# A change to a kernel

A Trainium2 kernel in raw Bass. Each change is traced through the code before it is run; then its result is given, and at the end why.

## The inputs

From the reference program:

~~~python
D_MODEL = 1024
BATCH = 1
SEQ = 256
DEPTH = 1
CONV_CH = 512
CONV_WIDTH = 31
N_HEADS = 8
HEAD_DIM = 64
ATTN_W = N_HEADS * HEAD_DIM
MOBA_BLOCK = 256
MOBA_TOPK = 3
Q_CHUNK = 128
N_EXPERTS = 32
TOP_K = 4
D_FF = D_MODEL
SWIGLU_LIMIT = 7.0
SWIGLU_ALPHA = 1.702
MOE_ROWS = 256
N_IN = 2 * CONV_CH + 3 * ATTN_W + 2 * D_MODEL
EPS = 1e-6
kernel_name = "hybrid_conformer_moba_moe_block"
_drawn_inputs = setup_inputs
def setup_inputs(seed: int = 0) -> dict:
    key = jax.random.key(seed)
    ks = jax.random.split(key, 20)
    L, D, C, A, E, F = DEPTH, D_MODEL, CONV_CH, ATTN_W, N_EXPERTS, D_FF
    n = jax.random.normal
    f32 = jnp.float32
    return {
        "x": n(ks[0], (BATCH, SEQ, D), f32),
        "norm1_g": 1.0 + 0.01 * n(ks[1], (L, D), f32),
        "w_in": n(ks[2], (L, D, N_IN), f32) * D ** -0.5,
        "b_gates": 0.01 * n(ks[3], (L, 2 * D), f32),
        "conv_dw": n(ks[4], (L, CONV_WIDTH, C), f32) * CONV_WIDTH ** -0.5,
        "conv_dw_b": 0.01 * n(ks[5], (L, C), f32),
        "conv_ln_g": 1.0 + 0.01 * n(ks[6], (L, C), f32),
        "conv_ln_b": 0.01 * n(ks[7], (L, C), f32),
        "w_conv_out": n(ks[8], (L, C, D), f32) * C ** -0.5,
        "q_norm_g": 1.0 + 0.01 * n(ks[9], (L, HEAD_DIM), f32),
        "k_norm_g": 1.0 + 0.01 * n(ks[10], (L, HEAD_DIM), f32),
        "w_attn_out": n(ks[11], (L, A, D), f32) * A ** -0.5,
        "w_out": n(ks[12], (L, D, D), f32) * D ** -0.5,
        "norm2_g": 1.0 + 0.01 * n(ks[13], (L, D), f32),
        "w_router": n(ks[14], (L, D, E), f32) * D ** -0.5,
        "b_router": 0.01 * n(ks[15], (L, E), f32),
        "w_up_gate": n(ks[16], (L, E, D, 2 * F), f32) * D ** -0.5,
        "b_up_gate": 0.01 * n(ks[17], (L, E, 2 * F), f32),
        "w_down": n(ks[18], (L, E, F, D), f32) * F ** -0.5,
        "b_down": 0.01 * n(ks[19], (L, E, D), f32),
    }
def setup_inputs(seed=0):
    import zlib
    import numpy as np
    out = dict(_drawn_inputs(seed))
    spreads = {}
    factors = {'norm1_g': 2.987,
     'b_gates': 8.0,
     'conv_dw_b': 8.72,
     'conv_ln_g': 68.217,
     'conv_ln_b': 76.35,
     'q_norm_g': 22.674,
     'k_norm_g': 8.0,
     'b_router': 10.332,
     'b_up_gate': 25.768,
     'b_down': 95.153,
     'norm2_g': 12.052}
    for name, (base, spread) in spreads.items():
        noise = np.random.default_rng([zlib.crc32(name.encode()), seed]).standard_normal(out[name].shape)
        drawn = base * np.exp(spread * noise) if base else spread * noise
        out[name] = __import__('jax').numpy.asarray(drawn.astype(out[name].dtype))
    for name, factor in factors.items():
        out[name] = (out[name] * factor).astype(out[name].dtype)
    return out
~~~

## The kernel

This version passes the check below. Parts that the changes do not touch are left out, as marked.

~~~python
import concourse.bass as bass
from concourse import mybir
from contextlib import ExitStack
F32 = mybir.dt.float32
F32R = mybir.dt.float32r
I32 = mybir.dt.int32
U32 = mybir.dt.uint32
ALU = mybir.AluOpType
ACT = mybir.ActivationFunctionType
AX = mybir.AxisListType
P = 128
T = 256
MT = T // P
D = 1024
KD = D // P
CC = 512
KC = CC // P
TAPS = 31
HEADS = 8
HD = 64
E = 32
TOPK = 4
FF = 1024
# ... lines 24 to 26 left out
SLOTS = 64
MAX_TILES = T // SLOTS
ITEMS = TOPK * T // SLOTS + E + 1
T_FIRST, T_EXPERT, T_TILE = 0, E + 1, E + 1 + ITEMS
TABLE = T_TILE + ITEMS
GROUPS = 9
FAR = 1e30
def hybrid_block(nc, x, norm1_g, w_in, b_gates, conv_dw, conv_dw_b, conv_ln_g, conv_ln_b, w_conv_out,
                 q_norm_g, k_norm_g, w_attn_out, w_out, norm2_g, w_router, b_router,
                 w_up_gate, b_up_gate, w_down, b_down, out):
    ctx = ExitStack()
    with ctx:
        def sb(name, shape, dt=F32):
# ... lines 40 to 55 stand in the diff
        gates = tmp(0, 4096, a=16)
# ... lines 57 to 63 stand in the diff
        sq = tmp(8320, 1024, a=KC)
        qn = tmp(9344, 1024, a=MT)
        kn = tmp(10368, 1024, a=MT)
        vv = tmp(11392, 1024, a=MT)
# ... lines 68 to 72 left out
        std_c = tmp(15872, 256)
        prod = sq[:, 0:2, :]
        hx = REG_H[:, :].rearrange("p (m d) -> p m d", m=MT)
        uT = REG_U[:, :].rearrange("p (k t) -> p k t", k=KD)
        mixT = uT
# ... lines 78 to 80 left out
        rows = REG_R[0:46, 512:640]
        dwr = REG_R[0:TAPS, 0:512]
        sc = [REG_R[:, 384 * i:384 * i + 384] for i in range(2)]
# ... lines 84 to 98 left out
        ones = sb("ones", [P, P])
# ... lines 100 to 102 left out
        epst = sb("epst", [P, 1])
        st = sb("st", [P, 24])
        ssqk = sb("ssqk", [P, 2 * MT * HEADS])
        rqk = sb("rqk", [P, 2 * MT * HEADS])
        mx = sb("mx", [P, 2, 2])
        nmx = sb("nmx", [P, 2, 2])
        sm = sb("sm", [P, 2, 2])
        rsm = sb("rsm", [P, 2, 2])
# ... lines 111 to 120 left out
        cum = sb("cum", [1, TABLE], I32)
# ... lines 122 to 129 left out
        g1c, g2c = par[:, 0:8], par[:, 8:16]
        bgc, dwb, lng, lnb = par[:, 16:32], par[:, 32:36], par[:, 36:40], par[:, 40:44]
        qg, kg = par[:, 44:45], par[:, 45:46]
# ... lines 133 to 147 stand in the diff
        ssx, qk_std, rqk_ready = sem("ssx"), sem("qk_std"), sem("rqk_ready")
        a_ready, sg_ready, q_copied, v_copied = [sem(n) for n in ("a_ready", "sg_ready", "q_copied", "v_copied")]
        s_full, s_read, t_full, t_read, o_full, o_read = [sem(n) for n in ("s_full", "s_read", "t_full", "t_read", "o_full", "o_read")]
        nmx_ready, exp_done, rsm_ready, pv_done = [sem(n) for n in ("nmx_ready", "exp_done", "rsm_ready", "pv_done")]
        cv_done, xc_ready, sqr_ready, std_ready, z_ready, sig_ready, cT_ready = [
            sem(n) for n in ("cv_done", "xc_ready", "sqr_ready", "std_ready", "z_ready", "sig_ready", "cT_ready")]
        gates_pre, gates_ready, mix_ready = [sem(n) for n in ("gates_pre", "gates_ready", "mix_ready")]
        ss2, std2, u2_ready, u2T_ready, v0_ready, expg, tab_ready, gTf, gT_ready, cum_ready = [
            sem(n) for n in ("ss2", "std2", "u2_ready", "u2T_ready", "v0_ready", "expg", "tab_ready", "gTf", "gT_ready", "cum_ready")]
        seeded = sem("seeded")
        bias_hi, bias_ready, cnt_ready, tiles_ready, ends_ready, past_ready = [
            sem(n) for n in ("bias_hi", "bias_ready", "cnt_ready", "tiles_ready", "ends_ready", "past_ready")]
        hot_ready, gathered, xt_ready, hotT_full, scattered, hotT_ready = [
            sem(n) for n in ("hot_ready", "gathered", "xt_ready", "hotT_full", "scattered", "hotT_ready")]
        up_done = [sem(f"up_done{c}") for c in range(KD)]
        down_done = [sem(f"down_done{c}") for c in range(4)]
        h_free, clip_ready, sigm_ready, act_ready, actT_full, actT_ready, y_high, y_ready, moe_step = [
            sem(n) for n in ("h_free", "clip_ready", "sigm_ready", "act_ready", "actT_full",
                             "actT_ready", "y_high", "y_ready", "moe_step")]
        out_left, out_right = sem("out_left"), sem("out_right")
        block = ctx.enter_context(nc.Block())
        win = w_in.rearrange("(k p) n -> p k n", p=P)
        stream = [(win[:, :, 512 * i:512 * i + 512], slots[i % 3].rearrange("p (k n) -> p k n", k=KD))
                  for i in range(GROUPS)]
        ATT_W, CONV_W, OUT_W = GROUPS, GROUPS + 1, GROUPS + 2
        stream.append((w_attn_out.rearrange("(k p) n -> p k n", p=P),
                       slots[ATT_W % 3].rearrange("p (k n) -> p k n", k=KC)))
        stream.append((w_conv_out.rearrange("(k p) n -> p k n", p=P),
                       slots[CONV_W % 3].rearrange("p (k n) -> p k n", k=KC)))
        wout = w_out.rearrange("(k p) n -> p k n", p=P)
# ... lines 178 to 190 stand in the diff
        U_TAB = U_LOG + 1
        U_GT = U_TAB + 1
# ... lines 193 to 198 stand in the diff
        def freed(eng, u):
            eng.wait_ge(bank_free[u % 4], u // 4 + 1)
        def used(eng, i):
# ... lines 202 to 208 stand in the diff
                sp.dma_start(down[:, 2 * c:2 * c + 2, :],
                             w_down[e, 2 * c * P:(2 * c + 2) * P, :].rearrange("(r p) n -> p r n", p=P)
                             ).then_inc(down_in[c], 16)
# ... lines 212 to 235 stand in the diff
                    for c in range(KD):
                        sp.wait_ge(up_done[c], first1)
                        sp.dma_start(up[a][:, c, :],
                                     w_up_gate[bass.ds(e, 1), c * P:(c + 1) * P, :].rearrange("e p n -> p (e n)")
                                     ).then_inc(up_in[a][c], 16)
                    for c in range(4):
                        sp.wait_ge(down_done[c], first1)
# ... lines 243 to 252 stand in the diff
                sp.dma_start(out[m * P:(m + 1) * P, :], outs[:, m, :]).then_inc(out_sem, 16)
            sp.wait_ge(out_sem, 16 * MT)
        @block.gpsimd
        def _(pool):
            nc.gpsimd.memset(ones[:], 1.0).then_inc(pool_step, 1)
            nc.gpsimd.memset(epst[:], EPS).then_inc(pool_step, 1)
            pool.wait_ge(pool_step, 2)
            nc.gpsimd.affine_select(out=ident[:], in_=ones[:], compare_op=ALU.is_equal, fill=0.0,
                                    base=0, pattern=[[-1, P]], channel_multiplier=1).then_inc(pool_const, 1)
            nc.gpsimd.affine_select(out=tri[:], in_=ones[:], compare_op=ALU.is_gt, fill=0.0,
                                    base=0, pattern=[[1, P]], channel_multiplier=-1).then_inc(pool_const, 1)
# ... lines 264 to 270 left out
            nc.gpsimd.affine_select(out=dist[:, 0:P], in_=dist[:, 0:P], compare_op=ALU.is_ge, fill=FAR,
                                    base=0, pattern=[[-1, P]], channel_multiplier=1).then_inc(pool_const, 1)
            nc.gpsimd.affine_select(out=dist[:, P:3 * P], in_=dist[:, P:3 * P], compare_op=ALU.is_ge, fill=FAR,
                                    base=P, pattern=[[-1, T]], channel_multiplier=1).then_inc(pool_const, 1)
            nc.gpsimd.memset(hp, 0.0).then_inc(pool_const, 1)
            nc.gpsimd.memset(half_of[:], 0.0).then_inc(pool_step, 1)
            pool.wait_ge(pool_step, 5)
            for q in range(4):
                pool.wait_ge(pool_const, 6 + 2 * q)
                nc.gpsimd.tensor_copy(pick[q * E:(q + 1) * E, :], ident[0:E, 0:E]).then_inc(pool_const, 1)
                c = (q % 2) * SLOTS
# ... lines 282 to 298 stand in the diff
            def step(ins):
# ... lines 300 to 332 stand in the diff
                    full(act, u)
                    nc.scalar.activation(t[:, m, :], bank[u % 4][:], ACT.Identity).then_inc(q_copied, 1)
                    for h in range(HEADS):
                        c = i * 16 + m * 8 + h
                        o = m * 512 + h * HD
                        ins = nc.scalar.activation(junk[:, o:o + HD], bank[u % 4][:, h * HD:(h + 1) * HD],
# ... lines 339 to 360 stand in the diff
                    nc.scalar.activation(s[:, 0:P], s[:, 0:P], ACT.Exp, bias=nmx[:, h % 2, 0:1], scale=HD ** -0.5,
# ... lines 362 to 387 stand in the diff
                step(nc.scalar.activation(junk2, hx[:, m, n * 512:(n + 1) * 512], ACT.Square,
                                          accum_out=st[:, 8 + 2 * m + n:9 + 2 * m + n]))
            for m in range(MT):
                step(nc.scalar.activation(st[:, 12 + m:13 + m], st[:, 8 + 2 * m:9 + 2 * m], ACT.Identity, bias=st[:, 9 + 2 * m:10 + 2 * m]))
            nc.scalar.activation(st[:, 14:16], st[:, 12:14], ACT.Sqrt, bias=epst[:], scale=1.0 / D).then_inc(std2, 1)
            for m in range(MT):
                act.wait_ge(v0_ready, m + 1)
                nc.scalar.activation(gt4[:, m, :], top[:, m, 0:TOPK], ACT.Exp, bias=st[:, 16 + m:17 + m],
                                     accum_out=st[:, 18 + m:19 + m]).then_inc(expg, 1)
# ... lines 397 to 415 left out
        def _(dve):
# ... lines 417 to 421 left out
            def step(ins):
                dve.wait_ge(dve_step, done(ins))
            full(dve, U_PAR)
            step(nc.vector.tensor_copy(par[:], bank[0][:, 0:46]))
            nc.vector.tensor_copy(dwT[:], bank[0][:, 64:64 + KC * TAPS].rearrange("p (c w) -> p c w", c=KC)).then_inc(bank_free[0], 1)
            dve.wait_ge(ssx, 1)
            step(nc.vector.reciprocal(st[:, 4:6], st[:, 2:4]))
            for m in range(MT):
                nc.vector.tensor_scalar(xn[:, m, :], hx[:, m, :], st[:, 4 + m:5 + m], None, ALU.mult).then_inc(xn_ready, 1)
            for m in range(MT):
                for b in range(2):
                    u = U_XT + 2 * m + b
                    full(dve, u)
                    nc.vector.tensor_tensor(uT[:, 4 * b:4 * b + 4, m * P:(m + 1) * P],
# ... lines 436 to 441 stand in the diff
                    freed(dve, u)
                nc.vector.tensor_tensor(hp[:, 2 * b:2 * b + 2, TAPS - 1:], aT[:, 2 * b:2 * b + 2, :],
                                        sq[:, 2 * b:2 * b + 2, :], ALU.mult).then_inc(a_ready, 1)
            dve.wait_ge(a_ready, 2)
            landed = [0] * KC
            for w in range(TAPS):
                for c in range(KC):
# ... lines 449 to 451 left out
                    else:
                        dve.wait_ge(dve_step, landed[c])
                        ins = nc.vector.scalar_tensor_tensor(cv[:, c, :], tap, dwT[:, c, w:w + 1], cv[:, c, :], ALU.mult, ALU.add)
                        if w == TAPS - 1 and c == KC - 1:
# ... lines 456 to 469 stand in the diff
                    slope = 2.0 ** (-8.0 * (h + 1) / HEADS)
                    dve.wait_ge(s_full, h + 1)
                    if h >= 2:
                        dve.wait_ge(t_full, h - 1)
                    nc.vector.scalar_tensor_tensor(s, dist, -slope * HD ** 0.5, S_BANKS[h % 2][:, 0:384],
                                                   ALU.mult, ALU.add).then_inc(s_read, 1)
                    dve.wait_ge(s_read, h + 1)
                    done(nc.vector.reduce_max(mx[:, h % 2, 0:1], s[:, 0:P], AX.X))
# ... lines 478 to 498 stand in the diff
                ins = nc.vector.tensor_scalar(xc[:, c, :], xc[:, c, :], lng[:, c:c + 1], lnb[:, c:c + 1], ALU.mult, ALU.add)
            ins.then_inc(z_ready, 1)
# ... lines 501 to 508 stand in the diff
                if b >= 1:
                    dve.wait_ge(mix_ready, b)
                nc.vector.tensor_tensor(prod, bank[u % 4][:].rearrange("p (a b) -> p a b", a=2),
                                        gates[:, 2 * b:2 * b + 2, :], ALU.mult).then_inc(bank_free[u % 4], 1)
# ... lines 513 to 518 stand in the diff
                full(dve, u)
                hs = hx[:, m, n * 512:(n + 1) * 512]
                nc.vector.tensor_tensor(hs, hs, bank[u % 4][:], ALU.add).then_inc(bank_free[u % 4], 1)
# ... lines 522 to 524 left out
            for m in range(MT):
                nc.vector.tensor_scalar(u2[:, m, :], hx[:, m, :], st[:, 6 + m:7 + m], None, ALU.mult).then_inc(u2_ready, 1)
# ... lines 527 to 603 left out
            with dve.Fori(0, items) as n:
# ... lines 605 to 620 left out
                for half in range(2):
                    r = slice(half * SLOTS, (half + 1) * SLOTS)
                    ins = nc.vector.tensor_tensor(ys[SLOTS:P, half, :], YR[r, :], ys[0:SLOTS, half, :].bitcast(F32), ALU.subtract)
# ... lines 624 to 628 left out
        def _(pe):
            mm = nc.tensor.matmul
            def claim(u):
                if u >= 4:
                    freed(pe, u - 4)
            def product(o, lhs, rhs, n):
                for k in range(n):
# ... lines 636 to 642 stand in the diff
            ins.then_inc(bank_full[0], 1)
            for m in range(MT):
                pe.wait_ge(xn_ready, m + 1)
                for b in range(2):
                    u = U_XT + 2 * m + b
                    claim(u)
                    for j in range(4):
# ... lines 650 to 682 stand in the diff
            def scores(h):
                r, c = head(h)
                if h < 2:
                    pe.wait_ge(qkT_ready, 4)
                else:
                    pe.wait_ge(s_read, h - 1)
                s = S_BANKS[h % 2]
# ... lines 690 to 696 stand in the diff
                    ins = nc.tensor.transpose(T_BANK[:, j * P:(j + 1) * P], sc[h % 2][:, j * P:(j + 1) * P], ident[:])
                ins.then_inc(t_full, 1)
            def attend(h):
                r, c = head(h)
                pe.wait_ge(t_read, h + 1)
                if h % 2 == 0 and h >= 2:
                    pe.wait_ge(o_read, h // 2)
                p = pT[h % 2]
                v = [vv[:, m, h * HD:(h + 1) * HD] for m in range(MT)]
                mm(O_BANK[r, 0:P], v[0], p[:, 0, :], start=True, stop=True)
# ... lines 707 to 766 stand in the diff
                for n in range(2):
                    ins = mm(acc[2 * m + n][:], ident[:], hx[:, m, n * 512:(n + 1) * 512], start=True, stop=False, skip_group_check=True)
            ins.then_inc(seeded, 1)
            for m in range(MT):
                pe.wait_ge(u2_ready, m + 1)
                for b in range(2):
# ... lines 773 to 777 left out
                    ins.then_inc(bank_full[u % 4], 1)
# ... lines 779 to 889 left out
~~~

## The check

Each version is built for the chip and then run in the instruction-level simulator with its race detector on. The run must end, and the outputs must be finite and agree with the reference within bounds. A version can fail by a data race, a semaphore race, a deadlock, NaN or inf, wrong values, a read of memory that it has not written, or a refusal by the build. The simulator fills memory that was never written with NaN and refuses most reads of bytes that still belong to an earlier tile.

## Change 1, to the kernel above

~~~diff
--- before.py
+++ after.py
@@ -40,16 +40,29 @@
             return ctx.enter_context(nc.sbuf_tensor(name, shape, dt))
         def sem(name):
             return ctx.enter_context(nc.semaphore(name))
-        UP_EVEN = sb("up_even", [P, KD * 2 * FF])
+        def sb_placed(name, columns):
+            t = sb(name, [P, columns])
+            return t, nc.sbuf_base - 4 * columns
+        UP_EVEN, EVEN_AT = sb_placed("up_even", KD * 2 * FF)
         UP_ODD = sb("up_odd", [P, KD * 2 * FF])
-        DOWN = sb("down", [P, KD * D])
+        DOWN, DOWN_AT = sb_placed("down", KD * D)
         up = [r[:, :].rearrange("p (k n) -> p k n", k=KD) for r in (UP_EVEN, UP_ODD)]
         down = DOWN[:, :].rearrange("p (k n) -> p k n", k=KD)
         REG_H = sb("reg_h", [P, 2048])
         REG_U = sb("reg_u", [P, 2048])
-        REG_E = sb("reg_e", [P, 4096])
+        REG_E, E_AT = sb_placed("reg_e", 4096)
         REG_R = sb("reg_r", [P, 1152])
         slots = [REG_E[:, :], DOWN[:, 0:4096], DOWN[:, 4096:8192]]
+        def part(name, at, column, n):
+            return nc.alloc_sbuf_tensor_at(name, [P, n], F32R, offset=at + 4 * column)
+        w_lo = [part("w_lo0", E_AT, 0, 4096), part("w_lo1", DOWN_AT, 0, 4096), part("w_lo2", DOWN_AT, 4096, 4096)]
+        w_hi = [part("w_hi0", EVEN_AT, 0, 4096), part("w_hi1", EVEN_AT, 4096, 4096)]
+        u_r = [part(n, EVEN_AT, 8192 + 2048 * i, 2048)[:, :].rearrange("p (k t) -> p k t", k=KD)
+               for i, n in enumerate(("u_hi", "u_lo"))]
+        ao_r = [part(n, EVEN_AT, 12288 + 1024 * i, 1024)[:, :].rearrange("p (k t) -> p k t", k=KC)
+                for i, n in enumerate(("ao_hi", "ao_lo"))]
+        cv_r = [part(n, EVEN_AT, 14336 + 1024 * i, 1024)[:, :].rearrange("p (k t) -> p k t", k=KC)
+                for i, n in enumerate(("cv_hi", "cv_lo"))]
         def tmp(at, n, **kw):
             v = UP_ODD[:, at:at + n]
             return v.rearrange("p (a b) -> p a b", **kw) if kw else v
@@ -57,7 +70,6 @@
         xn = tmp(0, 2048, a=MT)
         junk = tmp(2048, 1024)
         aT = tmp(4096, 1024, a=KC)
-        aoT = tmp(4096, 1024, a=KC)
         hp = tmp(5120, KC * (T + TAPS - 1), a=KC)
         cv = tmp(6272, 1024, a=KC)
         xc = tmp(7296, 1024, a=KC)
@@ -133,15 +145,23 @@
         bank = [ctx.enter_context(nc.psum_tensor(f"bank{i}", [P, 512], F32)) for i in range(8)]
         HG, HL, GA, YB = bank[0:4]
         S_BANKS, T_BANK, O_BANK = bank[4:6], bank[6], bank[7]
+        LN_SUM = O_BANK[:, T:2 * T]
         acc = bank[4:8]
-        x_in, par_in, small_in, bup_in, out_sem = [sem(n) for n in ("x_in", "par_in", "small_in", "bup_in", "out_sem")]
+        par_in, small_in, bup_in, out_sem = [sem(n) for n in ("par_in", "small_in", "bup_in", "out_sem")]
+        x_in = [sem(f"x_in{m}") for m in range(MT)]
         slot_in = [sem(f"slot_in{i}") for i in range(3)]
-        w_used = sem("w_used")
+        g0_in = [sem(f"g0_in{c}") for c in range(4)]
+        w_hi_ready, w_lo_ready = sem("w_hi_ready"), sem("w_lo_ready")
+        u_hi_ready, u_lo_ready = sem("u_hi_ready"), sem("u_lo_ready")
+        mix_hi, mix_lo = sem("mix_hi"), sem("mix_lo")
+        cv_hi, cv_lo, o_hi = sem("cv_hi"), sem("cv_lo"), sem("o_hi")
+        ln_sum, xc_done, std_done, rsm_inv = sem("ln_sum"), sem("xc_done"), sem("std_done"), sem("rsm_inv")
+        conv_gates = sem("conv_gates")
         up_in = [[sem(f"up_in{a}_{c}") for c in range(KD)] for a in range(2)]
         down_in = [sem(f"down_in{c}") for c in range(4)]
         bank_full = [sem(f"bank_full{i}") for i in range(4)]
         bank_free = [sem(f"bank_free{i}") for i in range(4)]
-        pool_const, pool_qk, pool_p = sem("pool_const"), sem("pool_qk"), sem("pool_p")
+        pool_const, qk_scaled, p_scaled = sem("pool_const"), sem("qk_scaled"), sem("p_scaled")
         act_step, dve_step, pool_step = sem("act_step"), sem("dve_step"), sem("pool_step")
         xn_ready, uT_ready = sem("xn_ready"), sem("uT_ready")
         qkT_full, qkT_ready = sem("qkT_full"), sem("qkT_ready")
@@ -178,13 +198,19 @@
         for half in range(2):
             stream.append((wout[:, :, 512 * half:512 * half + 512],
                            slots[(OUT_W + half) % 3].rearrange("p (k n) -> p k n", k=KD)))
+        def w_parts(i):
+            k = stream[i][1].shape[1]
+            return [t[:, :].rearrange("p (k n) -> p k n", k=k) for t in (w_hi[i % 2], w_lo[i % 3])]
+        def half_cols(w, b):
+            n = w.shape[2] // 2
+            return w[:, :, b * n:(b + 1) * n]
+        def arrived(eng, i):
+            eng.wait_ge(slot_in[i % 3], 16 * (i // 3 + (1 if i % 3 else 0)))
         U_PAR = 0
         U_XT = 1
         U_G = U_XT + 4
-        U_MEAN = U_G + 2 * GROUPS
-        U_ATT = U_MEAN + 1
-        U_VAR = U_ATT + 4
-        U_CONV = U_VAR + 1
+        U_ATT = U_G + 2 * GROUPS
+        U_CONV = U_ATT + 4
         U_OUT = U_CONV + 4
         U_U2T = U_OUT + 4
         U_LOG = U_U2T + 4
@@ -193,6 +219,8 @@
         U_ENDS = U_GT + 1
         U_ITEMS = U_ENDS + 1
         USES = U_GT + 1
+        SCORES = 4
+        EXPS = SCORES + 1
         LAST_USE = [U_G + 2 * i + 1 for i in range(GROUPS)] + [U_ATT + 3, U_CONV + 3, U_OUT + 1, U_OUT + 3]
         def full(eng, u):
             eng.wait_ge(bank_full[u % 4], u // 4 + 1)
@@ -202,7 +230,13 @@
             full(eng, LAST_USE[i])
         @block.sync
         def _(sp):
-            sp.dma_start(hx, x.rearrange("(m p) d -> p m d", p=P)).then_inc(x_in, 16)
+            for m in range(MT):
+                sp.dma_start(hx[:, m, :], x[m * P:(m + 1) * P, :]).then_inc(x_in[m], 16)
+            sp.dma_start(dwr, conv_dw).then_inc(par_in, 16)
+            sp.dma_start(rows[16:32, :], b_gates.rearrange("(r c) -> r c", c=P)).then_inc(par_in, 16)
+            for r, src in ((44, q_norm_g), (45, k_norm_g)):
+                sp.dma_start(rows[r:r + 1, :].rearrange("r (h d) -> r h d", h=2),
+                             src.rearrange("(r h d) -> r h d", r=1, h=1).to_broadcast([1, 2, HD])).then_inc(par_in, 16)
             def load_up(par_, c, e):
                 sp.dma_start(up[par_][:, c, :], w_up_gate[e, c * P:(c + 1) * P, :]).then_inc(up_in[par_][c], 16)
             def load_down(c, e):
@@ -212,24 +246,34 @@
             for i, (src, dst) in enumerate(stream):
                 if i >= 3:
                     used(sp, i - 3)
-                sp.dma_start(dst, src).then_inc(slot_in[i % 3], 16)
-                if 3 <= i < 3 + KD:
-                    load_up(0, i - 3, 0)
-            sp.wait_ge(mix_ready, 4)
-            for c in range(KD):
-                load_up(1, c, 1)
+                if i == 0:
+                    for c in range(4):
+                        sp.dma_start(dst[:, 2 * c:2 * c + 2, :], src[:, 2 * c:2 * c + 2, :]).then_inc(g0_in[c], 16)
+                else:
+                    sp.dma_start(dst, src).then_inc(slot_in[i % 3], 16)
+            load_up(0, 6, 0)
             used(sp, CONV_W)
+            load_up(0, 7, 0)
             load_down(0, 0)
             load_down(1, 0)
+            sp.wait_ge(mix_ready, 4)
+            for c in range(4):
+                load_up(1, c, 1)
             used(sp, OUT_W)
+            load_up(0, 2, 0)
+            load_up(0, 3, 0)
             load_down(2, 0)
             load_down(3, 0)
             used(sp, OUT_W + 1)
+            for c in (0, 1, 4, 5):
+                load_up(0, c, 0)
             for q in range(4):
                 sp.dma_start(bup[q * E:(q + 1) * E, :].rearrange("e (g f) -> e g f", g=2),
                              b_up_gate.rearrange("e (g h f) -> e g h f", g=2, h=2)[:, :, q % 2, :]).then_inc(bup_in, 16)
+            for c in range(4, KD):
+                load_up(1, c, 1)
             sp.wait_ge(cum_ready, 1)
-            with sp.Fori(1, E // 2) as pair:
+            with sp.Fori(1, E // 2 - 1) as pair:
                 for a in range(2):
                     e = sp.snap(2 * pair + a)
                     first1 = sp.value_load(cum[0:1, bass.ds(e + (T_FIRST - 1), 1)], min_val=1, max_val=ITEMS - 1)
@@ -243,10 +287,21 @@
                         sp.dma_start(down[:, 2 * c:2 * c + 2, :],
                                      w_down[bass.ds(e - 1, 1), 2 * c * P:(2 * c + 2) * P, :].rearrange(
                                          "e (r p) n -> p (e r) n", p=P)).then_inc(down_in[c], 16)
-            tail = sp.value_load(cum[0:1, T_FIRST + E - 1:T_FIRST + E], min_val=1, max_val=ITEMS - 1)
-            for c in range(4):
-                sp.wait_ge(down_done[c], tail)
-                load_down(c, E - 1)
+            firsts = [sp.value_load(cum[0:1, T_FIRST + e:T_FIRST + e + 1], min_val=1, max_val=ITEMS - 1)
+                      for e in range(E - 3, E)]
+            def last_up(e, first):
+                for c in range(KD):
+                    sp.wait_ge(up_done[c], first)
+                    load_up(e % 2, c, e)
+            def last_down(e, first):
+                for c in range(4):
+                    sp.wait_ge(down_done[c], first)
+                    load_down(c, e)
+            last_up(E - 2, firsts[0])
+            last_down(E - 3, firsts[0])
+            last_down(E - 2, firsts[1])
+            last_up(E - 1, firsts[1])
+            last_down(E - 1, firsts[2])
             for m in range(MT):
                 sp.wait_ge(out_left, m + 1)
                 sp.wait_ge(out_right, m + 1)
@@ -282,17 +337,12 @@
                 pool.wait_ge(pool_const, 7 + 2 * q)
                 nc.gpsimd.memset(half_of[q * E:(q + 1) * E, c:c + SLOTS], 1.0).then_inc(pool_const, 1)
             pool.wait_ge(pool_const, 14)
-            pool.wait_ge(rqk_ready, 1)
-            pool.wait_ge(q_copied, 4)
-            for i, t in enumerate((qn, kn)):
-                v = t.rearrange("p m (h d) -> p (m h) d", d=HD)
-                f = rqk[:, i * 16:i * 16 + 16].unsqueeze(2).to_broadcast([P, 16, HD])
-                nc.gpsimd.tensor_tensor(v, v, f, ALU.mult).then_inc(pool_qk, 1)
-            for h in range(HEADS):
-                pool.wait_ge(rsm_ready, h + 1)
-                s = sc[h % 2]
-                nc.gpsimd.tensor_scalar(s[:, 0:P], s[:, 0:P], rsm[:, h % 2, 0:1], None, ALU.mult).then_inc(pool_p, 1)
-                nc.gpsimd.tensor_scalar(s[:, P:3 * P], s[:, P:3 * P], rsm[:, h % 2, 1:2], None, ALU.mult).then_inc(pool_p, 1)
+            for i in range(1, len(stream)):
+                hi, lo = w_parts(i)
+                for b in range(2):
+                    pool.wait_ge(w_hi_ready, 2 * (i - 1) + b + 1)
+                    nc.gpsimd.tensor_tensor(half_cols(lo, b), half_cols(stream[i][1], b), half_cols(hi, b).bitcast(F32),
+                                            ALU.subtract).then_inc(w_lo_ready, 1)
         @block.scalar
         def _(act):
             steps = [0]
@@ -300,33 +350,36 @@
                 steps[0] += 1
                 ins.then_inc(act_step, 1)
                 act.wait_ge(act_step, steps[0])
-            r = 0
-            for src, n in ((norm1_g, 8), (norm2_g, 8), (b_gates, 16), (conv_dw_b, 4), (conv_ln_g, 4), (conv_ln_b, 4)):
+            for r, src, n in ((0, norm1_g, 8), (8, norm2_g, 8), (32, conv_dw_b, 4), (36, conv_ln_g, 4), (40, conv_ln_b, 4)):
                 act.dma_start(rows[r:r + n, :], src.rearrange("(r c) -> r c", c=P)).then_inc(par_in, 16)
-                r += n
-            for src in (q_norm_g, k_norm_g):
-                for half in range(2):
-                    act.dma_start(rows[r:r + 1, half * HD:(half + 1) * HD], src.rearrange("(r c) -> r c", r=1)).then_inc(par_in, 16)
-                r += 1
-            act.dma_start(dwr, conv_dw).then_inc(par_in, 16)
+            act.wait_ge(pool_const, 1)
+            for m in range(MT):
+                act.wait_ge(x_in[m], 16)
+                step(nc.scalar.activation(junk, hx[:, m, :], ACT.Square, accum_out=st[:, m:m + 1]))
+            nc.scalar.activation(st[:, 2:4], st[:, 0:2], ACT.Sqrt, bias=epst[:], scale=1.0 / D).then_inc(ssx, 1)
             act.dma_start(brt[:], b_router.partition_broadcast(P)).then_inc(small_in, 16)
             act.dma_start(wr[:], w_router.rearrange("(k p) n -> p k n", p=P)).then_inc(small_in, 16)
             act.dma_start(bdown[:], b_down).then_inc(small_in, 16)
-            act.wait_ge(x_in, 16)
-            act.wait_ge(pool_const, 1)
-            for m in range(MT):
-                step(nc.scalar.activation(junk, hx[:, m, :], ACT.Square, accum_out=st[:, m:m + 1]))
-            nc.scalar.activation(st[:, 2:4], st[:, 0:2], ACT.Sqrt, bias=epst[:], scale=1.0 / D).then_inc(ssx, 1)
+            for b in range(4):
+                freed(act, U_XT + b)
+            nc.scalar.activation(u_r[0], uT, ACT.Identity).then_inc(u_hi_ready, 1)
+            def weights_high(i, b):
+                arrived(act, i)
+                nc.scalar.activation(half_cols(w_parts(i)[0], b), half_cols(stream[i][1], b), ACT.Identity).then_inc(w_hi_ready, 1)
+            for b in range(2):
+                weights_high(1, b)
             for b in range(2):
                 u = U_G + b
                 full(act, u)
                 nc.scalar.activation(aT[:, 2 * b:2 * b + 2, :], bank[u % 4][:].rearrange("p (a b) -> p a b", a=2),
                                      ACT.Identity).then_inc(bank_free[u % 4], 1)
+                weights_high(2, b)
             for b in range(2):
                 u = U_G + 2 + b
                 full(act, u)
                 nc.scalar.activation(sq[:, 2 * b:2 * b + 2, :], bank[u % 4][:].rearrange("p (a b) -> p a b", a=2),
                                      ACT.Sigmoid).then_inc(bank_free[u % 4], 1)
+                weights_high(3, b)
             for i, t in enumerate((qn, kn)):
                 for m in range(MT):
                     u = U_G + 4 + 2 * i + m
@@ -339,22 +392,27 @@
                                                    ACT.Square, accum_out=ssqk[:, c:c + 1])
                     ins.then_inc(bank_free[u % 4], 1)
                     freed(act, u)
+                    weights_high(4 + i, m)
             nc.scalar.activation(rqk[:], ssqk[:], ACT.Sqrt, bias=epst[:], scale=1.0 / HD).then_inc(qk_std, 1)
             for m in range(MT):
                 u = U_G + 8 + m
                 full(act, u)
                 nc.scalar.activation(vv[:, m, :], bank[u % 4][:], ACT.Identity).then_inc(bank_free[u % 4], 1)
-            for i in range(17):
-                if i % 2 == 1 and i < 16:
-                    b = (i - 1) // 2
-                    u = U_G + 10 + b
-                    full(act, u)
-                    for c in range(2):
-                        k = 2 * b + c
-                        ins = nc.scalar.activation(gates[:, k, :], bank[u % 4][:, c * T:(c + 1) * T], ACT.Identity,
-                                                   bias=bgc[:, k:k + 1])
-                    ins.then_inc(bank_free[u % 4], 1)
-                h = i - 3
+                weights_high(6, m)
+            def gate_bank(b, func):
+                u = U_G + 10 + b
+                full(act, u)
+                for c in range(2):
+                    k = 2 * b + c
+                    ins = nc.scalar.activation(gates[:, k, :], bank[u % 4][:, c * T:(c + 1) * T], func, bias=bgc[:, k:k + 1])
+                ins.then_inc(bank_free[u % 4], 1)
+            for i in range(16):
+                if i % 2 == 1 and i < 13:
+                    gate_bank((i - 1) // 2, ACT.Identity)
+                if i % 2 == 0 and 2 <= i < 14:
+                    b = i // 2 - 1
+                    weights_high(7 + b // 2, b % 2)
+                h = i - EXPS
                 if 0 <= h < HEADS:
                     act.wait_ge(nmx_ready, h + 1)
                     s = sc[h % 2]
@@ -362,26 +420,41 @@
                                          accum_out=sm[:, h % 2, 0:1]).then_inc(exp_done, 1)
                     nc.scalar.activation(s[:, P:3 * P], s[:, P:3 * P], ACT.Exp, bias=nmx[:, h % 2, 1:2], scale=HD ** -0.5,
                                          accum_out=sm[:, h % 2, 1:2]).then_inc(exp_done, 1)
-                h = i - 4
+                if h == HEADS - 1:
+                    act.wait_ge(ln_sum, 2)
+                    nc.scalar.activation(std_c, LN_SUM, ACT.Sqrt, bias=epst[:], scale=1.0 / CC).then_inc(std_done, 1)
+                h = i - EXPS - 1
                 if 0 <= h < HEADS:
                     act.wait_ge(t_full, h + 1)
                     if h >= 2:
                         act.wait_ge(pv_done, h - 1)
                     nc.scalar.activation(pT[h % 2], T_BANK[:, 0:384].rearrange("p (a b) -> p a b", a=3),
                                          ACT.Identity).then_inc(t_read, 1)
-                if i >= 7 and i % 2 == 1 and (i - 7) // 2 < KC:
-                    c = (i - 7) // 2
+                c, odd = divmod(i - EXPS - 3, 2)
+                if c >= 0 and not odd:
                     act.wait_ge(pv_done, 2 * c + 2)
-                    nc.scalar.activation(aoT[:, c, :], O_BANK[:, 0:T], ACT.Identity).then_inc(o_read, 1)
-            for b in range(8):
-                freed(act, U_G + 10 + b)
-            nc.scalar.activation(gates, gates, ACT.Sigmoid).then_inc(gates_ready, 1)
-            freed(act, U_MEAN)
-            nc.scalar.activation(sq, xc, ACT.Square).then_inc(sqr_ready, 1)
-            full(act, U_VAR)
-            nc.scalar.activation(std_c, bank[U_VAR % 4][:, 0:T], ACT.Sqrt, bias=epst[:], scale=1.0 / CC).then_inc(bank_free[U_VAR % 4], 1)
+                    nc.scalar.activation(ao_r[0][:, c, :], O_BANK[:, 0:T], ACT.Identity).then_inc(o_hi, 1)
             act.wait_ge(z_ready, 1)
             nc.scalar.activation(sq, xc, ACT.Sigmoid).then_inc(sig_ready, 1)
+            for b in range(6):
+                freed(act, U_G + 10 + b)
+            nc.scalar.activation(gates[:, 0:12, :], gates[:, 0:12, :], ACT.Sigmoid).then_inc(gates_ready, 1)
+            gate_bank(6, ACT.Sigmoid)
+            weights_high(10, 0)
+            gate_bank(7, ACT.Sigmoid)
+            weights_high(10, 1)
+            act.wait_ge(cT_ready, 1)
+            nc.scalar.activation(cv_r[0], cv, ACT.Identity).then_inc(cv_hi, 1)
+            for b in range(2):
+                full(act, U_ATT + 2 * b + 1)
+                weights_high(OUT_W, b)
+            for b in range(4):
+                act.wait_ge(mix_ready, b + 1)
+                if b == 0:
+                    full(act, U_G + 2 * GROUPS - 1)
+                nc.scalar.activation(u_r[0][:, 2 * b:2 * b + 2, :], mixT[:, 2 * b:2 * b + 2, :], ACT.Identity).then_inc(mix_hi, 1)
+                if b % 2 == 1:
+                    weights_high(OUT_W + 1, b // 2)
             for j in range(4):
                 n, m = divmod(j, 2)
                 freed(act, U_OUT + j)
@@ -436,6 +509,10 @@
                                             bank[u % 4][:].rearrange("p (a b) -> p a b", a=4),
                                             g1c[:, 4 * b:4 * b + 4].unsqueeze(2).to_broadcast([P, 4, P]),
                                             ALU.mult).then_inc(bank_free[u % 4], 1)
+            for b in range(4):
+                freed(dve, U_XT + b)
+            dve.wait_ge(u_hi_ready, 1)
+            nc.vector.tensor_tensor(u_r[1], uT, u_r[0].bitcast(F32), ALU.subtract).then_inc(u_lo_ready, 1)
             dve.wait_ge(pool_const, 6)
             for b in range(2):
                 for u in (U_G + b, U_G + 2 + b):
@@ -456,14 +533,22 @@
                             ins.then_inc(cv_done, 1)
                         else:
                             landed[c] = done(ins)
-                if w == 24:
-                    dve.wait_ge(qk_std, 1)
-                    nc.vector.reciprocal(rqk[:], rqk[:]).then_inc(rqk_ready, 1)
+            dve.wait_ge(qk_std, 1)
+            nc.vector.reciprocal(rqk[:], rqk[:]).then_inc(rqk_ready, 1)
+            dve.wait_ge(rqk_ready, 1)
+            dve.wait_ge(q_copied, 4)
+            for i, t in enumerate((qn, kn)):
+                v = t.rearrange("p m (h d) -> p (m h) d", d=HD)
+                f = rqk[:, i * 16:i * 16 + 16].unsqueeze(2).to_broadcast([P, 16, HD])
+                nc.vector.tensor_tensor(v, v, f, ALU.mult).then_inc(qk_scaled, 1)
             for j in range(4):
                 i, m = divmod(j, 2)
                 dve.wait_ge(qkT_full, j + 1)
                 nc.vector.tensor_scalar((qT, kT)[i][:, :, m * P:(m + 1) * P], bank[4 + j][:].rearrange("p (a b) -> p a b", a=4),
                                         (qg, kg)[i], None, ALU.mult).then_inc(qkT_ready, 1)
+            def attention_low(c):
+                dve.wait_ge(o_hi, c + 1)
+                nc.vector.tensor_tensor(ao_r[1][:, c, :], O_BANK[:, 0:T], ao_r[0][:, c, :].bitcast(F32), ALU.subtract).then_inc(o_read, 1)
             for h in range(HEADS + 1):
                 if h < HEADS:
                     s = sc[h % 2]
@@ -478,21 +563,22 @@
                     step(nc.vector.reduce_max(mx[:, h % 2, 1:2], s[:, P:3 * P], AX.X))
                     nc.vector.tensor_scalar(nmx[:, h % 2, :], mx[:, h % 2, :], -HD ** -0.5, None, ALU.mult).then_inc(nmx_ready, 1)
                 if h >= 1:
+                    g = h - 1
                     dve.wait_ge(exp_done, 2 * h)
-                    nc.vector.reciprocal(rsm[:, (h - 1) % 2, :], sm[:, (h - 1) % 2, :]).then_inc(rsm_ready, 1)
-            full(dve, U_MEAN)
-            dve.wait_ge(cv_done, 1)
-            nc.vector.scalar_tensor_tensor(xc, bank[U_MEAN % 4][:, 0:T].unsqueeze(1).to_broadcast([P, KC, T]), -1.0 / CC, cv,
-                                           ALU.mult, ALU.add).then_inc(bank_free[U_MEAN % 4], 1)
-            def gated_attention(b):
-                u = U_ATT + b
-                full(dve, u)
-                dve.wait_ge(gates_ready, 1)
-                nc.vector.tensor_tensor(mixT[:, 2 * b:2 * b + 2, :], bank[u % 4][:].rearrange("p (a b) -> p a b", a=2),
-                                        gates[:, 8 + 2 * b:10 + 2 * b, :], ALU.mult).then_inc(bank_free[u % 4], 1)
-            for b in range(2):
-                gated_attention(b)
-            freed(dve, U_VAR)
+                    nc.vector.reciprocal(rsm[:, g % 2, :], sm[:, g % 2, :]).then_inc(rsm_ready, 1)
+                    dve.wait_ge(rsm_ready, h)
+                    s = sc[g % 2]
+                    nc.vector.tensor_scalar(s[:, 0:P], s[:, 0:P], rsm[:, g % 2, 0:1], None, ALU.mult).then_inc(p_scaled, 1)
+                    nc.vector.tensor_scalar(s[:, P:3 * P], s[:, P:3 * P], rsm[:, g % 2, 1:2], None, ALU.mult).then_inc(p_scaled, 1)
+                if h == 1:
+                    dve.wait_ge(ln_sum, 1)
+                    nc.vector.scalar_tensor_tensor(xc, LN_SUM.unsqueeze(1).to_broadcast([P, KC, T]), -1.0 / CC, cv,
+                                                   ALU.mult, ALU.add).then_inc(xc_done, 1)
+                    dve.wait_ge(xc_done, 1)
+                    nc.vector.tensor_tensor(sq, xc, xc, ALU.mult).then_inc(sqr_ready, 1)
+                if h >= 4 and h % 2 == 0:
+                    attention_low((h - 4) // 2)
+            dve.wait_ge(std_done, 1)
             step(nc.vector.reciprocal(rstd_c, std_c))
             step(nc.vector.tensor_tensor(xc, xc, rstd_c.unsqueeze(1).to_broadcast([P, KC, T]), ALU.mult))
             for c in range(KC):
@@ -501,8 +587,20 @@
             dve.wait_ge(z_ready, 1)
             dve.wait_ge(sig_ready, 1)
             nc.vector.tensor_tensor(cv, xc, sq, ALU.mult).then_inc(cT_ready, 1)
-            for b in range(2, 4):
-                gated_attention(b)
+            attention_low(3)
+            dve.wait_ge(cT_ready, 1)
+            dve.wait_ge(cv_hi, 1)
+            nc.vector.tensor_tensor(cv_r[1], cv, cv_r[0].bitcast(F32), ALU.subtract).then_inc(cv_lo, 1)
+            for b in range(4):
+                u = U_ATT + b
+                full(dve, u)
+                freed(dve, U_G + 2 * GROUPS - 1)
+                nc.vector.tensor_tensor(mixT[:, 2 * b:2 * b + 2, :], bank[u % 4][:].rearrange("p (a b) -> p a b", a=2),
+                                        gates[:, 8 + 2 * b:10 + 2 * b, :], ALU.mult).then_inc(bank_free[u % 4], 1)
+            def mix_low(b):
+                dve.wait_ge(mix_hi, b + 1)
+                m = slice(2 * b, 2 * b + 2)
+                nc.vector.tensor_tensor(u_r[1][:, m, :], mixT[:, m, :], u_r[0][:, m, :].bitcast(F32), ALU.subtract).then_inc(mix_lo, 1)
             for b in range(4):
                 u = U_CONV + b
                 full(dve, u)
@@ -513,6 +611,9 @@
                 freed(dve, u)
                 freed(dve, U_ATT + b)
                 nc.vector.tensor_tensor(mixT[:, 2 * b:2 * b + 2, :], mixT[:, 2 * b:2 * b + 2, :], prod, ALU.add).then_inc(mix_ready, 1)
+                if b >= 1:
+                    mix_low(b - 1)
+            mix_low(3)
             for j in range(4):
                 n, m = divmod(j, 2)
                 u = U_OUT + j
@@ -636,7 +737,7 @@
                     ins = mm(o, lhs(k), rhs(k), start=(k == 0), stop=(k == n - 1))
                 return ins
             pe.wait_ge(pool_const, 1)
-            pe.wait_ge(par_in, 16 * 11)
+            pe.wait_ge(par_in, 16 * 9)
             nc.tensor.transpose(bank[0][:, 0:46], rows, ident[0:46, 0:46])
             for c in range(KC):
                 ins = nc.tensor.transpose(bank[0][:, 64 + c * TAPS:64 + (c + 1) * TAPS], dwr[:, c * P:(c + 1) * P], ident[0:TAPS, 0:TAPS])
@@ -650,33 +751,58 @@
                         k = 4 * b + j
                         ins = nc.tensor.transpose(bank[u % 4][:, j * P:(j + 1) * P], xn[:, m, k * P:(k + 1) * P], ident[:])
                     ins.then_inc(bank_full[u % 4], 1)
+            def product3(o, lhs, rhs, n, before=None):
+                for k in range(n):
+                    if before:
+                        before(k)
+                    for i, (a, b) in enumerate(((0, 0), (0, 1), (1, 0))):
+                        ins = mm(o, lhs(a, k), rhs(b, k), start=(k == 0 and i == 0), stop=(k == n - 1 and i == 2))
+                return ins
+            def split(i, b):
+                pe.wait_ge(w_lo_ready, 2 * (i - 1) + b + 1)
             def channel_group_bank(i, b, after=None):
-                w = stream[i][1]
+                split(i, b)
+                w = w_parts(i)
                 u = U_G + 2 * i + b
                 claim(u)
                 for c in range(2):
                     ch = 2 * b + c
-                    ins = product(bank[u % 4][:, c * T:(c + 1) * T], lambda k: w[:, k, ch * P:(ch + 1) * P], lambda k: uT[:, k, :], KD)
+                    ins = product3(bank[u % 4][:, c * T:(c + 1) * T], lambda a, k: w[a][:, k, ch * P:(ch + 1) * P],
+                                   lambda a, k: u_r[a][:, k, :], KD)
                     if c == 1:
                         ins.then_inc(bank_full[u % 4], 1)
                     elif after:
                         after()
-                return ins
-            def arrived(i):
-                pe.wait_ge(slot_in[i % 3], 16 * (i // 3 + 1))
             for b in range(4):
                 freed(pe, U_XT + b)
-            for i in range(2):
-                arrived(i)
+            for b in range(2):
+                u = U_G + b
+                claim(u)
+                for c in range(2):
+                    ch = 2 * b + c
+                    for k in range(KD):
+                        if ch == 0 and k % 2 == 0:
+                            pe.wait_ge(g0_in[k // 2], 16)
+                        ins = mm(bank[u % 4][:, c * T:(c + 1) * T], stream[0][1][:, k, ch * P:(ch + 1) * P], uT[:, k, :],
+                                 start=(k == 0), stop=(k == KD - 1))
+                ins.then_inc(bank_full[u % 4], 1)
+            pe.wait_ge(u_lo_ready, 1)
+            for b in range(2):
+                channel_group_bank(1, b)
+            def token_group(i, base, before=None):
+                w = w_parts(i)
                 for b in range(2):
-                    channel_group_bank(i, b)
+                    split(i, b)
+                    for m in range(MT):
+                        u = base + m
+                        if b == 0:
+                            claim(u)
+                        ins = product3(bank[u % 4][:, b * T:(b + 1) * T], lambda a, k: u_r[a][:, k, m * P:(m + 1) * P],
+                                       lambda a, k: w[a][:, k, b * T:(b + 1) * T], KD, before if b == 0 and m == 0 else None)
+                        if b == 1:
+                            ins.then_inc(bank_full[u % 4], 1)
             for i in range(2, 5):
-                arrived(i)
-                w = stream[i][1]
-                for m in range(MT):
-                    u = U_G + 2 * i + m
-                    claim(u)
-                    product(bank[u % 4][:], lambda k: uT[:, k, m * P:(m + 1) * P], lambda k: w[:, k, :], KD).then_inc(bank_full[u % 4], 1)
+                token_group(i, U_G + 2 * i)
             def head(h):
                 q0 = (h % 2) * HD
                 return slice(q0, q0 + HD), h // 2
@@ -690,7 +816,7 @@
                 mm(s[:, 0:P], qT[r, c, 0:P], kT[r, c, 0:P], start=True, stop=True)
                 mm(s[:, P:3 * P], qT[r, c, P:T], kT[r, c, :], start=True, stop=True).then_inc(s_full, 1)
             def transposed_probs(h):
-                pe.wait_ge(pool_p, 2 * h + 2)
+                pe.wait_ge(p_scaled, 2 * h + 2)
                 if h >= 1:
                     pe.wait_ge(t_read, h)
                 for j in range(3):
@@ -707,60 +833,55 @@
                 mm(O_BANK[r, P:T], v[0], p[:, 1, :], start=True, stop=False)
                 mm(O_BANK[r, P:T], v[1], p[:, 2, :], start=False, stop=True).then_inc(pv_done, 1)
             def qk_transposes():
-                pe.wait_ge(pool_qk, 2)
+                pe.wait_ge(qk_scaled, 2)
                 for j in range(4):
                     i, m = divmod(j, 2)
                     for c in range(KC):
                         ins = nc.tensor.transpose(bank[4 + j][:, c * P:(c + 1) * P], (qn, kn)[i][:, m, c * P:(c + 1) * P], ident[:])
                     ins.then_inc(qkT_full, 1)
             def between(i):
-                if i == 1:
+                if i == SCORES - 1:
                     qk_transposes()
-                if 0 <= i - 2 < HEADS:
-                    scores(i - 2)
-                if 0 <= i - 4 < HEADS:
-                    transposed_probs(i - 4)
-                if 0 <= i - 5 < HEADS:
-                    if i == 5:
+                if 0 <= i - SCORES < HEADS:
+                    scores(i - SCORES)
+                if 0 <= i - SCORES - 2 < HEADS:
+                    transposed_probs(i - SCORES - 2)
+                if i == SCORES + 1:
+                    pe.wait_ge(cv_done, 1)
+                    product(LN_SUM, lambda k: ones[:], lambda k: cv[:, k, :], KC).then_inc(ln_sum, 1)
+                if i == SCORES + 4:
+                    pe.wait_ge(sqr_ready, 1)
+                    product(LN_SUM, lambda k: ones[:], lambda k: sq[:, k, :], KC).then_inc(ln_sum, 1)
+                if 0 <= i - SCORES - 3 < HEADS:
+                    if i == SCORES + 3:
                         freed(pe, U_G + 8)
                         freed(pe, U_G + 9)
-                    attend(i - 5)
+                    attend(i - SCORES - 3)
             for i in range(5, GROUPS):
-                arrived(i)
                 for b in range(2):
                     slot = 4 * (i - 5) + 2 * b
                     channel_group_bank(i, b, lambda: between(slot))
                     between(slot + 1)
-            pe.wait_ge(cv_done, 1)
-            claim(U_MEAN)
-            product(bank[U_MEAN % 4][:, 0:T], lambda k: ones[:], lambda k: cv[:, k, :], KC).then_inc(bank_full[U_MEAN % 4], 1)
             def branch(i, base, src, b):
-                w = stream[i][1]
+                if b % 2 == 0:
+                    split(i, b // 2)
+                w = w_parts(i)
                 u = base + b
                 claim(u)
                 for c in range(2):
                     ch = 2 * b + c
-                    ins = product(bank[u % 4][:, c * T:(c + 1) * T], lambda k: w[:, k, ch * P:(ch + 1) * P], lambda k: src[:, k, :], KC)
+                    ins = product3(bank[u % 4][:, c * T:(c + 1) * T], lambda a, k: w[a][:, k, ch * P:(ch + 1) * P],
+                                   lambda a, k: src[a][:, k, :], KC)
                 ins.then_inc(bank_full[u % 4], 1)
-            arrived(ATT_W)
             pe.wait_ge(o_read, KC)
             for b in range(4):
-                branch(ATT_W, U_ATT, aoT, b)
-            claim(U_VAR)
-            pe.wait_ge(sqr_ready, 1)
-            product(bank[U_VAR % 4][:, 0:T], lambda k: ones[:], lambda k: sq[:, k, :], KC).then_inc(bank_full[U_VAR % 4], 1)
-            arrived(CONV_W)
-            pe.wait_ge(cT_ready, 1)
+                branch(ATT_W, U_ATT, ao_r, b)
+            pe.wait_ge(cv_lo, 1)
             for b in range(4):
-                branch(CONV_W, U_CONV, cv, b)
-            pe.wait_ge(mix_ready, 4)
+                branch(CONV_W, U_CONV, cv_r, b)
             for n in range(2):
-                arrived(OUT_W + n)
-                w = stream[OUT_W + n][1]
-                for m in range(MT):
-                    u = U_OUT + 2 * n + m
-                    claim(u)
-                    product(bank[u % 4][:], lambda k: mixT[:, k, m * P:(m + 1) * P], lambda k: w[:, k, :], KD).then_inc(bank_full[u % 4], 1)
+                token_group(OUT_W + n, U_OUT + 2 * n,
+                            (lambda k: pe.wait_ge(mix_lo, k // 2 + 1)) if n == 0 else None)
             for j in range(4):
                 freed(pe, U_OUT + j)
             for m in range(MT):
~~~

### Trace

1. Hunks in the diff's order.
 - Placement: `sb_placed` and `part` alias F32R tensors onto UP_EVEN, DOWN and REG_E. UP_EVEN columns hold `w_hi` 0-8191, `u_r` 8192-12287, `ao_r` 12288-14335 and `cv_r` 14336-16383.
 - `aoT` goes. `LN_SUM` becomes columns 256-511 of `O_BANK` (bank 7). Semaphores are added and renamed.
 - `w_parts`, `half_cols` and `arrived` are added. U_MEAN and U_VAR go, so U_ATT=23, U_CONV=27, U_OUT=31.
 - SP: x and group 0 split, four parameter loads moved in, expert 0 and 1 loads reordered, last experts peeled.
 - Pool: the low parts of the weights, for groups 1 to 12.
 - ACT: `weights_high`, `gate_bank`, a new attention schedule, high parts of activations.
 - DVE: scaling, the layer norm inside attention, low parts.
 - PE: `product3`, `token_group`, LN sums in bank 7.

2. Do the parameter and x counts agree? ACT issues 5 loads on `par_in`; SP issues `dwr`, `b_gates` and two norms, 4. The wait is `16 * 9`. Rows 0, 8, 16, 32, 36, 40, 44 and 45 tile the 46 rows. Each `x_in[m]` reaches 16 before ACT reads `hx[:, m, :]`, and DVE follows through `ssx`. These agree.

3. `arrived`: group 1 waits 16 on slot 1; group 3 waits 16 on slot 0, because group 0 went to `g0_in`; group 4 waits 32 on slot 1; group 12 waits 64 on slot 0, after groups 3, 6, 9 and 12. Correct.

4. Expert loads over aliased bytes. `load_up(0, 6, 0)` writes columns 12288-14335 (`ao_r`) after the stream's last trip did `used(sp, 9)`, full at U_ATT+3. Chunk 7 (`cv_r`) follows `used(sp, CONV_W)`. Chunks 2 and 3 (`w_hi[1]`, last holding group 11) follow `used(sp, OUT_W)`. Chunks 0, 1, 4 and 5 follow group 12. DOWN halves are slots 1 and 2, released by groups 10 and 11. For the odd side, `mix_ready` 4 covers gates, `cv` and `xc`. These are ordered.

5. Peeled experts. `Fori(1, 15)` has pairs 1..14, so up loads reach expert 29 and down loads reach 28. Then up 30 waits cum[29], down 29 waits cum[29], down 30 waits cum[30], up 31 waits cum[30], down 31 waits cum[31]. Each waits for the end of the buffer's previous expert. Down 30 now precedes up 31, but its wait needs only expert 29 finished, whose weights are already requested. No cycle.

6. The order of `w_hi_ready`. ACT issues groups 1, 2, 3, 4, 5, 6, then 7, 7, 8, 8, 9, 9 at i = 2, 4, .., 12, then 10, 11, 12. Pool and PE count `2 * (i - 1) + b + 1`, which matches.

7. Does each write of `w_hi[i % 2]` follow PE's last read of group i-2 there? First trips: `weights_high(3, 0)` follows `full` of U_G+2, the bank of group 1, b=0, which reads columns 0-255 of each 512-column row. The write covers the same columns. Group 4 over group 2: `token_group` increments only at b=1, so the first full bank already implies both half-0 passes. Middle: at i=2, `weights_high(7, 0)` follows `gate_bank(0)`, group 5 b=0. All use k=8, n=512, so the halves coincide.

8. The shape changes at group 9. `w_parts` takes `k = stream[i][1].shape[1]`, and ATT_W uses `k=KC`, so its view is [P, 4, 1024]. `half_cols(w, 0)` is columns 0-511 of each 1024: flat columns 0-511, 1024-1535, 2048-2559, 3072-3583. In group 7's [P, 8, 512] view those are the whole rows k = 0, 2, 4, 6, including columns 256-511, which belong to group 7's b=1 half.
 At i=10, b=4, so ACT issues `weights_high(9, 0)` into `w_hi[1]`. It has waited on `gate_bank(4)` at i=9, full of U_G+14, which is group 7 b=0 only. PE's b=1 bank (U_G+15) still reads `w[0][:, k, 256:512]` from those bytes. Does another wait order it?

9. Other waits before that write. `arrived(act, 9)` needs slot 0's third load, issued after `used(sp, 6)`: group 6, not 7. The exponentials at i=9 need scores(4), at slot 8; the T_BANK copy needs `t_full` 4 from slot 9, just after group 7 b=0. `weights_high` comes first in trip 10. `gate_bank(5)`, which would cover U_G+15, runs only at i=11. Nothing closes it. Pool's low part for (7, 1) also reads those high bytes; `split(7, 1)` makes PE wait for Pool, but nothing makes ACT wait for either. This is a write after read without order, on overlapping bytes.

10. The same mismatch returns twice. `weights_high(10, 0)` over group 8 follows only `gate_bank(6)`, while group 8 b=1 remains. `weights_high(OUT_W, 0)` follows full of U_ATT+1. It writes columns 0-255 of each 512-row, so flat 512-767, which in group 9's view are k=0 columns 512-767, read by U_ATT+2. Here PE goes straight on to that bank, so the overlap in time is likely too.

11. Bank 7. DVE at h=1 increments `p_scaled`, then reads `LN_SUM` into `xc`. PE's attend(0) at slot 7 waits `t_read` 1, which needs `p_scaled` but not `xc_done`. The PE write to bank 7 is therefore not ordered after that DVE read. ACT's `std_c` read at i=12 likewise has no order against later attends. The bytes differ, but the Trainium skill's PSUM page says any two engines on one bank and quadrant at once collide, even at disjoint columns. This is a second, timing-dependent hazard of the same kind.

12. Is there a deadlock in the new interleave? The first LN sum at slot 5 needs only `cv_done`, finished before the scaling. The second, at slot 8, needs `sqr_ready` from DVE at h=1, which needs `ln_sum` 1 and the exponentials of head 0. ACT does these at i=5 after gate bank 2, complete before slot 6. No cycle there. The LN `start` clears find no open group in bank 7.

13. Operands: DVE and ACT write F32R in SBUF, and subtractions read high parts through `.bitcast(F32)`. Pool touches SBUF only. Left-out lines include uses of the renumbered units; nothing printed contradicts them.

14. Weighing: placement, counts and expert loads hold. The fault is the half split by columns across two different row lengths: ACT's high parts of groups 9, 10 and 11 overwrite `w_hi` bytes that PE still has to read, with no semaphore between. It holds on every schedule as an ordering gap, and wrong values would only be its consequence. The bank 7 hazard points the same way. The forecast is that the race detector stops the run with a data race.

Verdict before the run: it fails with a data race (chance of passing: 6 in 100).

### Result

The version failed with a data race.

~~~text
RaceCondition: Single-core race (core 0)
WRITE(w_hi1_53) without proper synchronization with prior op READ(w_hi1_53) which is Pool instruction #38, but this WRITE is only synchronized with Pool instructions through #37.
Prior Instruction I-461 :  PL TensorTensor wait:S[w_hi_ready]>=14 out=[dt.float32r@w_lo1_50_set+256:[[4096, 128], [512, 8], [1, 256]]] in=[dt.float32@down_set+256:[[8192, 128], [512, 8], [1, 256]], dt.float32@w_hi1_53_set+256:[[4096, 128], [512, 8], [1, 256]]] op=AluOpType.subtract  update:S[w_lo_ready]++1
Current Instruction I-637 : ACT Activation wait:S[slot_in0]>=48 out=[dt.float32r@w_hi1_53_set:[[4096, 128], [1024, 4], [1, 512]]] in=[dt.float32@reg_e_set:[[4096, 128], [1024, 4], [1, 512]], 0, 1, 0] func=ActivationFunctionType.Identity  update:S[w_hi_ready]++1
~~~

## Trying a fix

Steps 8 and 9 found it: I-637 is `weights_high(9, 0)`, I-461 Pool's low part of (7, 1), its read #38 unordered. Step 10's two repeats belong to it; group 12 over group 10 is another. From `ATT_W` on, ACT must await group i-2's last use.

~~~diff
--- before.py
+++ after.py
@@ -365,4 +365,6 @@
             nc.scalar.activation(u_r[0], uT, ACT.Identity).then_inc(u_hi_ready, 1)
             def weights_high(i, b):
+                if i >= ATT_W:
+                    used(act, i - 2)
                 arrived(act, i)
                 nc.scalar.activation(half_cols(w_parts(i)[0], b), half_cols(stream[i][1], b), ACT.Identity).then_inc(w_hi_ready, 1)
~~~

PE's last bank of group i-2 follows `split(i - 2, 1)`, so the wait covers Pool's reads too. The risk is a cycle. At i=10 ACT now needs slot 10, whose `transposed_probs(4)` and `attend(3)` rest on ACT's trip 9, already issued. The last banks of groups 8, 9 and 10 need nothing ACT does later. The bank 7 accesses of step 11 and left-out code remain uncertain, so a pass is likely but not sure. Chance of passing: 76 in 100.

The patched version failed with a data race.

~~~text
PsumBankConflict: PSUM bank conflict (core 0): Activation READ(bank7) and the earlier PE WRITE(bank7) both use PSUM bank 7, partitions 0-31, and nothing orders them: the earlier instruction is PE instruction #798 and engine Activation is only synchronized with PE instructions through #795. Two engines may not access one 2048-byte PSUM bank within the same 32-partition quadrant at the same time, reads included and whether or not their bytes overlap (here partitions 0-63 on PE and 0-127 on Activation): the bank is one single-ported RAM per partition and the hardware does not arbitrate. On trn2 the NEFF runs to completion and NRT reports TRAINIUM_NC_ERROR_TYPE_PSUM_COLLISION (NRT_EXEC_COMPLETED_WITH_ERR, code 1004), a colliding read can return corrupted data and a colliding Activation or DVE write is mostly dropped; measured for every pairing of a PE write, an Activation read or write and a DVE read or write in one block, clean across quadrants and across banks. Order the two with a semaphore wait, or put them on different banks. (neuron-cc's scheduler fences such pairs, in a pass conco
~~~

### A second try, on top of the first

The run raises no `w_hi1` race now; another fault that the first one hid shows. The message, cut at its end, names an Activation read of bank 7 unordered with PE #798. It fits the `std_c` read of `LN_SUM`, which change 1 put in bank 7. In ACT's trip 12 the newest PE progress it knows is `t_full` 6, likely #795. PE then issues `attend(4)`'s three matmuls, partitions 0-63, likely #796 to #798, without awaiting `std_done`. Step 11's DVE read is ordered: `transposed_probs(1)` waits for `p_scaled` 4 before `attend(0)`. The read needs a moment without PE writes or DVE reads. After `pv_done` 8 no attend remains, `o_read` 3 is behind it, and `o_hi` 4 still holds DVE back, so it belongs there.

~~~diff
--- before.py
+++ after.py
@@ -423,7 +423,4 @@
                     nc.scalar.activation(s[:, P:3 * P], s[:, P:3 * P], ACT.Exp, bias=nmx[:, h % 2, 1:2], scale=HD ** -0.5,
                                          accum_out=sm[:, h % 2, 1:2]).then_inc(exp_done, 1)
-                if h == HEADS - 1:
-                    act.wait_ge(ln_sum, 2)
-                    nc.scalar.activation(std_c, LN_SUM, ACT.Sqrt, bias=epst[:], scale=1.0 / CC).then_inc(std_done, 1)
                 h = i - EXPS - 1
                 if 0 <= h < HEADS:
@@ -436,4 +433,7 @@
                 if c >= 0 and not odd:
                     act.wait_ge(pv_done, 2 * c + 2)
+                    if c == KC - 1:
+                        act.wait_ge(ln_sum, 2)
+                        nc.scalar.activation(std_c, LN_SUM, ACT.Sqrt, bias=epst[:], scale=1.0 / CC).then_inc(std_done, 1)
                     nc.scalar.activation(ao_r[0][:, c, :], O_BANK[:, 0:T], ACT.Identity).then_inc(o_hi, 1)
             act.wait_ge(z_ready, 1)
~~~

Attends write only columns 0-255, so the sums survive until trip 14, and the later seeding of bank 7 is behind `std_done` through DVE. No cycle appears: DVE waits for `std_done` only after its attention loop, and `attend(7)` needs nothing beyond that loop and ACT's trip 13. `std_done` is still incremented once. The remaining risk is a further hidden race, in the late expert loads or left-out code, or a wrong value. Chance of passing: 80 in 100.

The patched version passed the check.

The run confirms both patches together within the check; the patched version was not run on a chip. They cure the faults: the write in `w_hi` now follows the older group's last bank, and the `std_c` read follows the last `attend`. Given up is some overlap. ACT holds back head 5's exponentials until group 7 is done, and DVE gets `std_done` only after `attend(7)`. The printed lines show no further place to mend.

## Why change 1 failed

A buffer may be overwritten only after its last reader; the message itself states this. Before the change there were no `w_hi` tensors: PE read the stream slots, and SP reloaded a slot only after `used`, which waits for a whole group.

The second rule is per bank and quadrant: two engines need an order there even on different columns, as the message and the Trainium skill's PSUM page say. Before, the variance sums went to `bank[U_VAR % 4]`, under `bank_full` and `bank_free`, apart from the attends in bank 7.

The Trainium skill's overview page calls unsynchronised concurrent access to one memory a real hazard, so a chip could compute wrong low parts or products (not run).

The trace in hindsight. The forecast of a data race was right; steps 8 and 9 decided it.

Step 10, "returns twice": it returns three times, the third being `weights_high(OUT_W + 1, 0)` over group 10, which followed only `mix_ready` 2. Step 14's "groups 9, 10 and 11" omits 12. Step 10, "follows only `gate_bank(6)`": ACT had also waited for `pv_done` 8, from slot 14 inside group 8, b=1, which leaves only that bank's second channel block open.

Step 11 saw the second fault, which stopped the first try. Its "no order against later attends" is too wide: `attend(6)` waits for `t_read` 7, which ACT gives after the `std_c` read, so `attend(6)` and `attend(7)` were ordered. `attend(4)` and `attend(5)` were open. Its gap at `attend(0)` does not exist, as the second try shows.

To carry over. When one buffer is refilled in halves under views of different row length, list the flat columns of each half and require every reader of the old view that they touch, on every engine, to be covered by a wait before the write. When a result moves to a PSUM bank that others use, order its writes and reads against every other engine's access to the same bank and quadrant, whatever the columns.
